# A change to a kernel

A Trainium2 kernel in raw Bass. Each change is traced through the code before it is run; then its result is given, and at the end why.

## The inputs

From the reference program:

~~~python
D_MODEL = 2048
BATCH = 1
SEQ = 256
DEPTH = 1
CHUNK = 64
EPS = 1e-6
GLA_HEADS = 4
GLA_WIDTH = D_MODEL // 2
GLA_DV = GLA_WIDTH // GLA_HEADS
GLA_DK = GLA_DV // 2
GLA_QK = GLA_HEADS * GLA_DK
GLA_GATE_RANK = 16
GLA_TAU = 16.0
MLSTM_HEADS = 4
MLSTM_WIDTH = D_MODEL - GLA_WIDTH
MLSTM_DV = MLSTM_WIDTH // MLSTM_HEADS
MLSTM_DK = MLSTM_DV // 2
MLSTM_QK = MLSTM_HEADS * MLSTM_DK
CONV_WIDTH = 4
IN_SPLITS = (GLA_QK, GLA_QK, GLA_WIDTH, GLA_WIDTH, GLA_GATE_RANK,
             MLSTM_QK, MLSTM_QK, MLSTM_WIDTH, MLSTM_WIDTH, MLSTM_HEADS, MLSTM_HEADS)
IN_COLS = sum(IN_SPLITS)
PEER_HEADS = 8
N_KEYS = 128
N_EXPERTS = N_KEYS * N_KEYS
PEER_QDIM = 256
PEER_TOPK = 16
PEER_BLOCK = 128
PLE_DIM = 256
kernel_name = "hybrid_gla_mlstm_peer_ple"
_drawn_inputs = setup_inputs
def setup_inputs(seed: int = 0) -> dict:
    key = jax.random.key(seed)
    ks = jax.random.split(key, 24)
    f32 = jnp.float32
    def nrm(k, shape, scale):
        return jax.random.normal(k, shape, f32) * scale
    def gain(k, shape):
        return 1.0 + 0.02 * jax.random.normal(k, shape, f32)
    return {
        "x": nrm(ks[0], (BATCH, SEQ, D_MODEL), 1.0),
        "p": nrm(ks[1], (DEPTH, BATCH, SEQ, PLE_DIM), 1.0),
        "norm_mix": gain(ks[2], (DEPTH, D_MODEL)),
        "w_in": nrm(ks[3], (DEPTH, D_MODEL, IN_COLS), D_MODEL ** -0.5),
        "gla_gate_up": nrm(ks[4], (DEPTH, GLA_GATE_RANK, GLA_QK), GLA_GATE_RANK ** -0.5),
        "gla_gate_bias": nrm(ks[5], (DEPTH, GLA_QK), 0.1),
        "gla_norm": gain(ks[6], (DEPTH, GLA_WIDTH)),
        "mlstm_conv_w": nrm(ks[7], (DEPTH, CONV_WIDTH, 2 * MLSTM_QK), CONV_WIDTH ** -0.5),
        "mlstm_conv_b": nrm(ks[8], (DEPTH, 2 * MLSTM_QK), 0.02),
        "mlstm_igate_bias": nrm(ks[9], (DEPTH, MLSTM_HEADS), 0.1),
        "mlstm_fgate_bias": 3.0 + 3.0 * jax.random.uniform(ks[10], (DEPTH, MLSTM_HEADS), f32),
        "mlstm_norm": gain(ks[11], (DEPTH, MLSTM_WIDTH)),
        "w_out": nrm(ks[12], (DEPTH, GLA_WIDTH + MLSTM_WIDTH, D_MODEL), (GLA_WIDTH + MLSTM_WIDTH) ** -0.5),
        "norm_ffn": gain(ks[13], (DEPTH, D_MODEL)),
        "peer_query": nrm(ks[14], (DEPTH, D_MODEL, PEER_HEADS * PEER_QDIM), D_MODEL ** -0.5),
        "peer_sub_keys": nrm(ks[15], (DEPTH, PEER_HEADS, 2, N_KEYS, PEER_QDIM // 2), (PEER_QDIM // 2) ** -0.5),
        "peer_u": nrm(ks[16], (DEPTH, N_EXPERTS, D_MODEL), D_MODEL ** -0.5),
        "peer_v": nrm(ks[17], (DEPTH, N_EXPERTS, D_MODEL), 0.5),
        "norm_ple": gain(ks[18], (DEPTH, D_MODEL)),
        "w_ple": nrm(ks[19], (DEPTH, PLE_DIM, D_MODEL), PLE_DIM ** -0.5),
        "w_ple_gate": nrm(ks[20], (DEPTH, D_MODEL, D_MODEL), D_MODEL ** -0.5),
        "norm_final": gain(ks[21], (D_MODEL,)),
    }
def setup_inputs(seed=0):
    import zlib
    import numpy as np
    out = dict(_drawn_inputs(seed))
    spreads = {}
    factors = {'gla_norm': 24.06,
     'mlstm_conv_b': 3.103,
     'mlstm_igate_bias': 64.0,
     'mlstm_norm': 26.463,
     'norm_ple': 200.0,
     'norm_final': 21.194,
     'norm_ffn': 9.271}
    for name, (base, spread) in spreads.items():
        noise = np.random.default_rng([zlib.crc32(name.encode()), seed]).standard_normal(out[name].shape)
        drawn = base * np.exp(spread * noise) if base else spread * noise
        out[name] = __import__('jax').numpy.asarray(drawn.astype(out[name].dtype))
    for name, factor in factors.items():
        out[name] = (out[name] * factor).astype(out[name].dtype)
    return out
~~~

## The kernel

This version passes the check below. Parts that the changes do not touch are left out, as marked.

~~~python
from contextlib import ExitStack
import concourse.bass as bass
from concourse import mybir
F32 = mybir.dt.float32
F32R = mybir.dt.float32r
BF16 = mybir.dt.bfloat16
I32 = mybir.dt.int32
U32 = mybir.dt.uint32
U8 = mybir.dt.uint8
ALU = mybir.AluOpType
ACT = mybir.ActivationFunctionType
AXX = mybir.AxisListType.X
P = 128
def build(nc, x, p, norm_mix, w_in, gate_up, gate_bias, gla_norm, conv_w, conv_b, ig_bias, fg_bias,
          mlstm_norm, w_out, norm_ffn, peer_query, sub_keys, peer_u, peer_v, norm_ple, w_ple,
          w_ple_gate, norm_final, out):
    _, S, D = x.shape
    NB = S // P
    KT = D // P
    CW = 512
    NQ = 4
    KQ = KT // NQ
# ... lines 23 to 30 left out
    CONV = conv_w.shape[1]
    PH, NK = sub_keys.shape[1], sub_keys.shape[3]
    TOPK = 16
    G = NB * PH
    PLE = p.shape[3]
    LEVELS = P.bit_length() - 1
    DEEP = 4
# ... lines 38 to 43 left out
    NA = (GLR + GATES - C2) // CW
    ND = D // CW
    gB, gG = NA, NA + ND
# ... lines 47 to 50 left out
    with ctx:
        KB = 1024
        def at(name, shape, dt, off):
            return nc.alloc_sbuf_tensor_at(name, shape, dt, offset=off)
        base, top = 16512, 229344
        used = [base]
        def next_to(name, shape, dt):
# ... lines 58 to 61 left out
            t = at(name, shape, dt, used[0])
            used[0] += (size + 31) // 32 * 32
            return t
# ... lines 65 to 80 stand in the diff
        NPAR = 4 * KT + 4 + CONV * 8 + 8
        par = next_to("par", [P, NPAR], F32)
        mask = next_to("mask", [P, LEVELS + 1, P], U8)
        cbias = next_to("cbias", [P, P], F32)
        zero16 = next_to("zero16", [P, CW], BF16)
        diag = next_to("diag", [P, DEEP, P], F32)
        stat = next_to("stat", [P, 64], F32)
        nwt = next_to("nwt", [P, 8], F32)
        scope = used[0]
        pM, pG, pP, pF, pB, pC, pCB = 0, KT, 2 * KT, 3 * KT, 4 * KT, 4 * KT + 4, 4 * KT + 4 + 8 * CONV
# ... lines 91 to 98 left out
        tfp = next_to("tfp", [P, 2, KT // 2, P], F32)
# ... lines 100 to 123 left out
        off_tq = used[0]
        t_q = next_to("t_q", [P, KT, S], F32)
        wple = at("wple", [P, PLE // P, D], F32, off_tq)
# ... lines 127 to 132 stand in the diff
        hn = u_ring[:, 2:4, :]
        off_qt = used[0]
        qt = next_to("qt", [P, 4, S], F32)
        pin = at("pin", [P, NB, PLE], F32, off_qt)
        pt = at("pt", [P, PLE // P, S], F32, off_qt + 2 * KB)
# ... lines 138 to 153 left out
        idxu = next_to("idxu", [P, 2, TOPK], U32)
        idxv = next_to("idxv", [P, 2, TOPK], U32)
# ... lines 156 to 159 left out
        wgt = next_to("wgt", [P, TOPK], F32)
        tick = next_to("tick", [P, 2 * TOPK + 8], F32)
# ... lines 162 to 166 left out
        acc = [pair("acc0"), pair("acc1")]
        mix = [pair("mix0"), pair("mix1")]
# ... lines 169 to 172 left out
        keys_in, nffn_in, nfin_in, p_in, wple_in = (sem(n) for n in ("keys_in", "nffn_in", "nfin_in", "p_in", "wple_in"))
        raw_in = [sem(f"raw_in{q}") for q in range(NQ)]
        hi_done, lo_done, slice_used = sem("hi_done"), sem("lo_done"), sem("slice_used")
# ... lines 176 to 179 left out
        tf_ready, thi_done, tlo_done = sem("tf_ready"), sem("thi_done"), sem("tlo_done")
        ssq_ready, var_ready, sqrt_ready = sem("ssq_ready"), sem("var_ready"), sem("sqrt_ready")
        src_ready = sem("src_ready")
# ... lines 183 to 195 left out
        score_ready, score_taken = sem("score_ready"), sem("score_taken")
        rs_ready = sem("rs_ready")
        xn2_ready, h_ready, h_chunk = sem("xn2_ready"), sem("h_ready"), sem("h_chunk")
        idx_ready, idx_taken, idx_moved = sem("idx_ready"), sem("idx_taken"), sem("idx_moved")
        u_in = [sem(f"u_in{i}") for i in range(DEEP)]
        v_in = [sem(f"v_in{i}") for i in range(DEEP)]
        v_free_dve = sem("v_free_dve")
        u_free, v_free = sem("u_free"), sem("v_free")
        top_ready, gelu_ready, w_ready, diag_ready = sem("top_ready"), sem("gelu_ready"), sem("w_ready"), sem("diag_ready")
        exp_ready = sem("exp_ready")
        peer_ready, peer_taken = sem("peer_ready"), sem("peer_taken")
        pt_ready, ple_ready, gate_ready, gate_last = sem("pt_ready"), sem("ple_ready"), sem("gate_ready"), sem("gate_last")
# ... lines 208 to 214 left out
        names += ["pt"] + [f"pl{c}" for c in range(ND)] + [f"tG{i}" for i in range(4)]
        M = {n: i for i, n in enumerate(names)}
# ... lines 217 to 222 stand in the diff
        def free_sem(name):
            return mix_free[M[name] % 2]
        def take_mix(pe, name):
            m = M[name]
            if m >= n_before_peer and m < n_before_peer + 2:
                pe.wait_ge(peer_taken, 1)
            elif m >= 2:
                pe.wait_ge(mix_free[m % 2], m // 2)
# ... lines 231 to 233 left out
        def src_blocks(phase):
            return {"A": h, "B": y, "G": h}[phase]
        def part(t, phase, i):
# ... lines 237 to 254 stand in the diff
            return acc[1][:, (hh % 2) * CW:(hh % 2 + 1) * CW]
        def qt_of(hh):
            return qt[:, 2 * (hh % 2):2 * (hh % 2) + 2, :]
        with nc.Block() as block:
            @block.sync
            def _(sp):
                for b in range(NB):
                    sp.dma_start(h[:, b, :], x[0, b * P:(b + 1) * P, :]).then_inc(x_in[b], 16)
                sp.wait_ge(par_in, 16 * 8)
                sp.wait_ge(wsm_in, 32)
                def stream(w, g0, n, col0):
                    quarter = slices(w)
                    def chunk(g, col):
                        for q in range(NQ):
                            if not (isinstance(g, int) and g == 0):
                                sp.wait_ge(lo_done, g * NQ + q - NQ + 1)
# ... lines 271 to 283 left out
                def query_slice_used(c, q):
                    if q == NQ - 1:
                        sp.wait_ge(q_ready, 2 * c + 2)
                    else:
                        sp.wait_ge(q_used, c * (NQ - 1) + q + 1)
                quarter = slices(peer_query[0])
                for c in range(ND):
                    for q in range(NQ):
                        if c == 0:
                            sp.wait_ge(lo_done, (gG - 1) * NQ + q + 1)
                        else:
                            query_slice_used(c - 1, q)
                        sp.dma_start(raw[:, q, :, :], quarter[q][:, :, c * CW:(c + 1) * CW]).then_inc(raw_in[q], 16)
# ... lines 297 to 303 stand in the diff
                sp.dma_start(nrow[:, :], norm_final.partition_broadcast(P)).then_inc(nfin_in, 16)
                stream(w_ple_gate[0], gG + 1, ND - 1, CW)
                for b in range(NB):
                    sp.wait_ge(out_ready[b], 1)
                    sp.dma_start(out[0, b * P:(b + 1) * P, :], hn[:, b, :]).then_inc(out_done, 16)
                sp.wait_ge(out_done, 16 * NB)
            @block.gpsimd
            def _(pool):
                nc.gpsimd.memset(ident[:, :], 0.0)
                pool.drain()
                nc.gpsimd.affine_select(out=ident[:, :], in_=ident[:, :], compare_op=ALU.not_equal, fill=1.0,
                                        base=0, pattern=[[-1, P]], channel_multiplier=1)
# ... lines 316 to 323 left out
                nc.gpsimd.affine_select(out=cbias[:, :], in_=cbias[:, :], compare_op=ALU.is_ge, fill=BIG,
                                        base=0, pattern=[[1, P]], channel_multiplier=-1)
                nc.gpsimd.affine_select(out=sel[:, :, :], in_=sel[:, :, :], compare_op=ALU.not_equal, fill=1.0,
                                        base=0, pattern=[[-1, H], [0, P]], channel_multiplier=1)
                pool.drain().then_inc(const_ready, 1)
                pool.wait_ge(tlo_done, 8)
# ... lines 330 to 333 left out
                nc.gpsimd.tensor_copy(i16[:, :], ti[:, 0, :]).then_inc(const_ready, 1)
                u_rows, v_rows = peer_u[0], peer_v[0]
# ... lines 336 to 342 stand in the diff
                        nc.gpsimd.tensor_copy(idxv[:, e, :], idxu[:, 1 - e, :]).then_inc(idx_moved, 1)
                    if up:
                        pool.wait_ge(idx_ready, g + 1)
                        tock(1)
                        nc.gpsimd.tensor_copy(idxu[:, e, :], idxn[:, :]).then_inc(idx_taken, 1)
                        pool.wait_ge(idx_taken, g + 1)
                        tock(2)
# ... lines 350 to 357 stand in the diff
                            pool.wait_ge(u_free, g * TOPK + k + 1)
                            nc.gpsimd.tensor_tensor(tick[:, 2 * k:2 * k + 1], tick[:, 2 * TOPK + 4:2 * TOPK + 5], tick[:, 2 * TOPK + 5:2 * TOPK + 6], ALU.add)
                            nc.gpsimd.indirect_dma_start(
                                u_ring[:, k % DEEP, :], None, u_rows,
# ... lines 362 to 373 stand in the diff
                                bass.IndirectOffsetOnAxis(idxv[:, e, k:k + 1], 0)).then_inc(v_in[k % DEEP], 16)
                nc.gpsimd.memset(tick[:, :], 0.0)
# ... lines 376 to 388 stand in the diff
                    act.activation(junk, src, ACT.Square, accum_out=stat[:, 2 * phase_no + b:2 * phase_no + b + 1]).then_inc(ssq_ready, 1)
                def rms_sqrt(n, lo, hi):
                    act.wait_ge(var_ready, n)
                    act.activation(stat[:, 16 + lo:16 + hi], stat[:, 8 + lo:8 + hi], ACT.Sqrt).then_inc(sqrt_ready, 1)
                def t_hi_part(phase, items=range(4)):
                    no = PH_NO[phase]
                    for i in items:
                        act.wait_ge(tf_ready, 4 * no + i + 1)
                        act.activation(part(tokens_of(phase)[0], phase, i), staged(phase, i), ACT.Copy).then_inc(thi_done, 1)
# ... lines 398 to 413 stand in the diff
                rows(pG, gla_norm.rearrange("a (k p) -> (a k) p", p=P), KT // 2)
                rows(pG + KT // 2, mlstm_norm.rearrange("a (k p) -> (a k) p", p=P), KT // 2)
                rows(pP, norm_ple.rearrange("a (k p) -> (a k) p", p=P), KT)
# ... lines 417 to 479 left out
                def act_slot(s):
# ... lines 481 to 485 left out
                    if s in (18, 19):
                        act.drain()
                        act.wait_ge(const_ready, 1)
                        for c in range((s - 18) * H, (s - 17) * H):
                            ins = act.activation(conv[:, c, :], cin[:, c, 0:S], ACT.Identity, bias=par[:, pCB + c:pCB + c + 1],
                                                 scale=par[:, pC + c:pC + c + 1])
# ... lines 492 to 534 left out
                def softmax_top(g):
                    act.wait_ge(top_ready, g + 1)
                    act.activation(ex[:, :], topc[:, :], ACT.Exp, bias=esm[:, 0:1], accum_out=esm[:, 1:2]).then_inc(exp_ready, 1)
                def gelu_of(g):
                    act.wait_ge(u_free, DEEP + TOPK * (g + 1))
                    act.activation(act_a[:, :], dots[:, :], ACT.Gelu_apprx_tanh).then_inc(gelu_ready, 1)
                def diags(g, picks=range(TOPK)):
                    if picks[0] == 0:
                        act.wait_ge(w_ready, g + 1)
                    for k in picks:
                        act.wait_ge(v_free, g * TOPK + k + 1)
                        act.activation(diag[:, k % DEEP, :], ident[:, :], ACT.Copy, scale=wgt[:, k:k + 1]).then_inc(diag_ready, 1)
                def take_ple(c):
                    wait_mix(act, f"pl{c}")
                    act.activation(ple_tile(c), mix_of(f"pl{c}")[:, :].rearrange("p (b n) -> p b n", b=NB), ACT.Copy).then_inc(free_sem(f"pl{c}"), 1)
# ... lines 550 to 553 left out
                gelu_of(0)
                for g in range(1, 1 + PH - EARLY):
                    softmax_top(g)
# ... lines 557 to 586 stand in the diff
                    act.wait_ge(slice_used, NQ * (gG + c + 1))
                    for b in range(NB):
                        ins = act.activation(gt[:, c % 2, b, :], acc_view(gG + c)[:, b, :], ACT.Sigmoid, scale=stat[:, 20 + b:21 + b])
                    ins.then_inc(acc_free[(gG + c) % 2], 1)
# ... lines 591 to 600 stand in the diff
                            rms_sqrt(4, 4, 6)
                        if q == 1 and g == gG + 1:
# ... lines 603 to 608 left out
                act.wait_ge(slice_used, NQ * (gG + ND))
                for b in range(NB):
                    act.activation(gt[:, (ND - 1) % 2, b, :], acc_view(gG + ND - 1)[:, b, :], ACT.Sigmoid,
                                   scale=stat[:, 20 + b:21 + b]).then_inc(gate_last, 1)
# ... lines 613 to 619 left out
            def _(dve):
# ... lines 621 to 638 left out
                def t_scale(phase, gain, i):
                    name = f"t{phase}{i}"
                    dve.drain()
                    wait_mix(dve, name)
                    dst = staged(phase, i)
                    n, w = dst.shape[1], dst.shape[2]
                    first = gain + (4 * i if phase == "Q" else 8 * item(phase, i)[1])
                    w_done = tq_ready if phase == "Q" else tf_ready
                    V.tensor_tensor(dst, mix_of(name)[:, :].rearrange("p (k t) -> p k t", t=w),
                                    par[:, first:first + n].unsqueeze(2).to_broadcast([P, n, w]), ALU.mult).then_inc(free_sem(name), 1)
                    dve.drain().then_inc(w_done, 1)
                def t_lo_part(phase, i):
                    dve.wait_ge(thi_done, 4 * PH_NO[phase] + i + 1)
                    hi, lo = tokens_of(phase)
                    V.tensor_tensor(part(lo, phase, i), staged(phase, i), part(hi, phase, i).bitcast(F32),
                                    ALU.subtract).then_inc(tlo_done, 1)
# ... lines 655 to 664 stand in the diff
                dve.drain().then_inc(v_free, DEEP)
                wait_mix(dve, "par")
                V.tensor_copy(par[:, :], mix_of("par")[:, 0:NPAR]).then_inc(free_sem("par"), 1)
                dve.drain()
                for b in range(NB):
                    rms_scale(b + 1, b + 1, b, b + 1)
                    V.tensor_scalar(diag[:, b, :], ident[:, :], stat[:, 16 + b:17 + b], None, ALU.mult).then_inc(src_ready, 1)
# ... lines 672 to 976 left out
                def current_top(g):
                    V.tensor_copy(topc[:, :], cv[:, :])
                    V.tensor_scalar(esm[:, 0:1], cv[:, 0:1], -1.0, None, ALU.mult)
                    dve.drain().then_inc(top_ready, 1)
                def products(g, b, picks=range(TOPK), select=None):
                    for k in picks:
                        dve.wait_ge(u_in[k % DEEP], 16 * (TOPK // DEEP) * g + 16 * (k // DEEP + 1))
                        V.tensor_tensor_reduce(out=u_ring[:, k % DEEP, :], in0=u_ring[:, k % DEEP, :], in1=xn2[:, b, :],
                                               scale=1.0, scalar=0.0, op0=ALU.mult, op1=ALU.add,
                                               accum_out=dots[:, k:k + 1]).then_inc(u_free, 1)
                        if select is not None and k < STAGES:
                            top_k_stage(select, k)
                def weights(g):
                    dve.wait_ge(exp_ready, g + 1)
                    V.reciprocal(esm[:, 2:3], esm[:, 1:2])
                    dve.drain()
                    dve.wait_ge(gelu_ready, g + 1)
                    V.scalar_tensor_tensor(wgt[:, :], ex[:, :], esm[:, 2:3], act_a[:, :], ALU.mult, ALU.mult).then_inc(w_ready, 1)
# ... lines 995 to 1019 left out
                def add_half(b, pairs, i):
# ... lines 1021 to 1023 left out
                    dve.drain().then_inc(src_ready, 1)
                def one_group(g, b, more=()):
# ... lines 1026 to 1029 left out
                        take_scores(hh)
                    weights(g)
                one_group(1, 0, (4, 5))
# ... lines 1033 to 1079 stand in the diff
                        dve.wait_ge(nfin_in, 16)
                    dve.drain()
                    V.tensor_tensor(hn[:, :, cols], h[:, :, cols], nrow[:, cols].unsqueeze(1).to_broadcast([P, NB, CW]), ALU.mult)
                def add_ple(c):
# ... lines 1084 to 1087 left out
                    dve.drain()
                    hv = h[:, :, c * CW:(c + 1) * CW]
# ... lines 1090 to 1096 stand in the diff
                            dve.drain().then_inc(rs_ready, 1)
                        if q == 2 and g > gG:
                            add_ple(g - gG - 1)
                            gain_of(g - gG - 1)
                cols = slice((ND - 1) * CW, D)
                for b in range(NB):
# ... lines 1103 to 1106 left out
                    V.tensor_tensor(h[:, b, cols], h[:, b, cols], gb, ALU.add).then_inc(h_ready, 1)
# ... lines 1108 to 1115 left out
            def _(pe):
                T = nc.tensor
                def transposes(phase, items=range(4)):
                    src = src_blocks(phase)
                    for i in items:
# ... lines 1121 to 1127 stand in the diff
                            if phase == "A":
                                ins = T.matmul(o, src[:, b, kt * P:(kt + 1) * P], diag[:, b, :], start=True, stop=True)
                            else:
                                ins = T.transpose(o, src[:, b, kt * P:(kt + 1) * P], ident[:, :])
                        ins.then_inc(mix_ready, 1)
# ... lines 1133 to 1152 stand in the diff
                        for c in range(CW // P):
                            for n, (w, a) in enumerate(((w_hi, t_hi), (w_hi, t_lo), (w_lo, t_hi))):
                                ins = T.matmul(acc[set_no][:, c * S:(c + 1) * S], w[:, s_slot, k, c * P:(c + 1) * P], a[:, kt, :],
                                               start=(kt == 0 and n == 0 and c % 2 == 0), stop=(kt == KT - 1 and n == 2),
                                               skip_group_check=True)
                    ins.then_inc(slice_used, 1)
# ... lines 1159 to 1165 stand in the diff
                pe.wait_ge(par_in, 16 * 8)
                T.transpose(mix_of("par")[:, 0:NPAR], stack[:, :], ident[0:NPAR, 0:NPAR]).then_inc(mix_ready, 1)
                transposes("A")
                pe.wait_ge(tlo_done, 2)
# ... lines 1170 to 1342 left out
                for b, pairs in enumerate((mix, acc)):
                    if b == 1:
                        pe.wait_ge(score_taken, PH)
                    if b == 0:
                        for i in range(2):
                            last = max(m for m in range(n_before_peer) if m % 2 == i)
                            pe.wait_ge(mix_free[i], last // 2 + 1)
# ... lines 1350 to 1358 stand in the diff
                                               v_ring[:, k % DEEP, j * CW:(j + 1) * CW], start=False, stop=False, skip_group_check=True)
                            ins.then_inc(v_free, 1)
                            if between is not None:
                                between(k)
                    def query_between(g):
                        def between(k):
                            if g < PH - EARLY:
                                query(EARLY + g, (k,))
                            if g > 0 and k == 1:
                                scores(EARLY + g - 1)
                        return between
# ... lines 1370 to 1376 stand in the diff
                        pe.wait_ge(p_in, 16)
                        for bb in range(NB):
                            for k in range(PLE // P):
# ... lines 1380 to 1386 stand in the diff
                                pe.wait_ge(wple_in, 16)
                            for bb in range(NB):
                                for k in range(PLE // P):
# ... lines 1390 to 1420 stand in the diff
def kernel(**inputs):
    import numpy as _np
# ... lines 1423 to 1436 left out
~~~

## The check

Each version is built for the chip and then run in the instruction-level simulator with its race detector on. The run must end, and the outputs must be finite and agree with the reference within bounds. A version can fail by a data race, a semaphore race, a deadlock, NaN or inf, wrong values, a read of memory that it has not written, or a refusal by the build. The simulator fills memory that was never written with NaN and refuses most reads of bytes that still belong to an earlier tile.

## Change 1, to the kernel above

~~~diff
--- before.py
+++ after.py
@@ -65,16 +65,14 @@
         h = next_to("h", [P, NB, D], F32)
         t_hi = next_to("t_hi", [P, KT, S], F32R)
         t_lo = next_to("t_lo", [P, KT, S], F32R)
-        w_hi_gate = at("w_hi_gate", [P, 2, KQ, CW], F32R, base + 16 * KB)
-        w_lo_gate = at("w_lo_gate", [P, 2, KQ, CW], F32R, base + 32 * KB)
+        t_hi_gate = at("t_hi_gate", [P, KT, S], F32R, base + 16 * KB)
+        t_lo_gate = at("t_lo_gate", [P, KT, S], F32R, base + 32 * KB)
         sc = at("sc", [P, G, 2 * NK], F32, base + 16 * KB)
         raw = next_to("raw", [P, NQ, KQ, CW], F32)
         off_w = used[0]
         w_hi = next_to("w_hi", [P, 2, KQ, CW], F32R)
         w_lo = next_to("w_lo", [P, 2, KQ, CW], F32R)
         v_ring = at("v_ring", [P, DEEP, D], F32, off_w)
-        t_hi_gate = at("t_hi_gate", [P, KT, S], F32R, off_w)
-        t_lo_gate = at("t_lo_gate", [P, KT, S], F32R, off_w + 16 * KB)
         conv = at("conv", [P, 2 * H, S], F32, used[0])
         nrow = next_to("nrow", [P, D], F32)
         ident = next_to("ident", [P, P], F32)
@@ -127,6 +125,10 @@
         off_u = used[0]
         u_ring = next_to("u_ring", [P, DEEP, D], F32)
         keys = at("keys", [P, 2 * PH, P], F32, off_u)
+        gate_at = [off_tq, off_w, off_w + 16 * KB]
+        wg_hi = [at(f"wg_hi{i}", [P, KQ, CW], F32R, o) for i, o in enumerate(gate_at)]
+        wg_lo = [at(f"wg_lo{i}", [P, KQ, CW], F32R, o + 8 * KB) for i, o in enumerate(gate_at)]
+        tfp_gate = at("tfp_gate", [P, 2, KT // 2, P], F32, scope + 8 * KB)
         gt = at("gt", [P, 2, NB, CW], F32, off_u)
         ple01 = at("ple01", [P, 2, NB, CW], F32, scope)
         junk_g = [xn2[:, 1, :], u_ring[:, 1, :]]
@@ -217,6 +219,8 @@
         def ple_tile(c):
             return (ple01 if c < 2 else ple23)[:, c % 2, :, :]
         def mix_of(name):
+            if name in ("tG2", "tG3"):
+                return acc[int(name[-1]) - 2]
             return mix[M[name] % 2]
         def wait_mix(eng, name):
             eng.wait_ge(mix_ready, M[name] + 1)
@@ -237,18 +241,22 @@
             b, kh = item(phase, i)
             return t[:, kh * 8:kh * 8 + 8, b * P:(b + 1) * P]
         def staged(phase, i):
-            return t_q[:, 4 * i:4 * i + 4, :] if phase == "Q" else tfp[:, i % 2, :, :]
-        dve_picks = range(DEEP - 1, TOPK, DEEP)
-        pe_picks = [k for k in range(TOPK) if k not in dve_picks]
-        def free_before(k):
-            return DEEP + (G - 1) * TOPK + pe_picks.index(k - DEEP) + 1
+            return t_q[:, 4 * i:4 * i + 4, :] if phase == "Q" else (tfp_gate if phase == "G" else tfp)[:, i % 2, :, :]
+        dve_picks = range(1, TOPK, 2)
+        pe_picks = range(0, TOPK, 2)
+        last_rows = [(False, 0), (False, 1), (True, 0), (False, 2), (True, 1), (False, 3), (True, 2), (False, 4),
+                     (True, 3), (False, 5), (True, 4), (False, 6), (True, 5), (True, 6), (True, 7), (False, 7)]
         L0 = 11
         PH_NO = {"A": 0, "B": 1, "G": 2}
         EARLY = 6
         def tokens_of(phase):
             return (t_hi_gate, t_lo_gate) if phase == "G" else (t_hi, t_lo)
-        def weights_of(s):
-            return (w_hi_gate, w_lo_gate) if s >= NQ * gG else (w_hi, w_lo)
+        def high_of(s):
+            return wg_hi[(s - NQ * gG) % 3][:, :, :] if s >= NQ * gG else w_hi[:, s % 2, :, :]
+        def low_of(s):
+            return wg_lo[(s - NQ * gG) % 3][:, :, :] if s >= NQ * gG else w_lo[:, s % 2, :, :]
+        def acc_of(g):
+            return (mix + acc)[g - gG] if g >= gG else acc[g % 2]
         def q_bank(hh):
             return acc[0][:, (hh % 2) * CW:(hh % 2 + 1) * CW]
         def score_bank(hh):
@@ -297,7 +305,7 @@
                 quarter = slices(w_ple_gate[0])
                 for q in range(NQ):
                     if q == NQ // 2:
-                        sp.wait_ge(v_in[DEEP - 1], 16 * (TOPK // DEEP) * G)
+                        sp.wait_ge(v_in[DEEP - 1], 16 * ((TOPK // DEEP) * (G - 1) + len(pe_picks) // DEEP))
                     query_slice_used(ND - 1, q)
                     sp.dma_start(raw[:, q, :, :], quarter[q][:, :, 0:CW]).then_inc(raw_in[q], 16)
                 sp.wait_ge(xn2_ready, NB)
@@ -336,7 +344,7 @@
                 def tock(i):
                     c = 2 * TOPK + i
                     nc.gpsimd.tensor_tensor(tick[:, c:c + 1], tick[:, c + 4:c + 5], tick[:, c + 4:c + 5], ALU.add)
-                def step(g, e, up, down, lead=0, last=False):
+                def step(g, e, up, down, lead=0):
                     if down:
                         pool.wait_ge(idx_taken, g)
                         tock(0)
@@ -350,8 +358,6 @@
                     if down:
                         pool.wait_ge(idx_moved, g)
                         tock(3)
-                    if lead:
-                        pool.dma_start(wple[:, :, :], w_ple[0].rearrange("(k p) n -> p k n", p=P)).then_inc(wple_in, 16)
                     for i in range(TOPK + lead):
                         if up and i < TOPK:
                             k = i
@@ -362,12 +368,7 @@
                                 bass.IndirectOffsetOnAxis(idxu[:, e, k:k + 1], 0)).then_inc(u_in[k % DEEP], 16)
                         if down and i >= lead:
                             k = i - lead
-                            if not last or k < DEEP:
-                                pool.wait_ge(v_free, (g - 1) * TOPK + k + 1)
-                            elif k in dve_picks:
-                                pool.wait_ge(v_free_dve, k // DEEP)
-                            else:
-                                pool.wait_ge(v_free, free_before(k))
+                            pool.wait_ge(v_free, (g - 1) * TOPK + k + 1)
                             nc.gpsimd.tensor_tensor(tick[:, 2 * k + 1:2 * k + 2], tick[:, 2 * TOPK + 4:2 * TOPK + 5], tick[:, 2 * TOPK + 5:2 * TOPK + 6], ALU.add)
                             nc.gpsimd.indirect_dma_start(
                                 v_ring[:, k % DEEP, :], None, v_rows,
@@ -376,13 +377,35 @@
                 pool.drain()
                 step(0, 0, True, False)
                 step(1, 1, True, True)
-                with pool.Fori(2, G - 2, 2) as g:
+                with pool.Fori(2, PH, 2) as g:
                     step(g, 0, True, True)
                     step(g + 1, 1, True, True)
+                pool.wait_ge(score_ready, PH)
                 pool.dma_start(pin[:, :, :], p[0, 0].rearrange("(b q) n -> q b n", q=P)).then_inc(p_in, 16)
+                pool.dma_start(wple[:, :, :], w_ple[0].rearrange("(k p) n -> p k n", p=P)).then_inc(wple_in, 16)
+                with pool.Fori(PH, G - 2, 2) as g:
+                    step(g, 0, True, True)
+                    step(g + 1, 1, True, True)
                 step(G - 2, 0, True, True)
                 step(G - 1, 1, True, True, lead=2)
-                step(G, 0, False, True, last=True)
+                pool.wait_ge(idx_taken, G)
+                tock(0)
+                nc.gpsimd.tensor_copy(idxv[:, 0, :], idxu[:, 1, :]).then_inc(idx_moved, 1)
+                pool.wait_ge(idx_moved, G)
+                tock(3)
+                for for_pe, j in last_rows:
+                    k = (pe_picks if for_pe else dve_picks)[j]
+                    if for_pe:
+                        pool.wait_ge(v_free, (G - 1) * TOPK + j + 1)
+                    elif j < DEEP:
+                        pool.wait_ge(u_free, G * TOPK + j + 1)
+                    else:
+                        pool.wait_ge(v_free_dve, j - DEEP + 1)
+                    nc.gpsimd.tensor_tensor(tick[:, k:k + 1], tick[:, 2 * TOPK + 4:2 * TOPK + 5], tick[:, 2 * TOPK + 5:2 * TOPK + 6], ALU.add)
+                    ring, landed = (v_ring, v_in) if for_pe else (u_ring, u_in)
+                    nc.gpsimd.indirect_dma_start(
+                        ring[:, j % DEEP, :], None, v_rows,
+                        bass.IndirectOffsetOnAxis(idxv[:, 0, k:k + 1], 0)).then_inc(landed[j % DEEP], 16)
             @block.scalar
             def _(act):
                 def rms_square(src, junk, phase_no, b):
@@ -398,16 +421,18 @@
                 def split_hi(s):
                     g, q = s // NQ, s % NQ
                     act.wait_ge(raw_in[q], 16 * (g + 1 + (ND if g >= gG else 0)))
-                    if s >= 2:
+                    if s >= NQ * gG + 3:
+                        act.wait_ge(slice_used, s - 2)
+                    elif 2 <= s < NQ * gG:
                         act.wait_ge(slice_used, s - 1)
-                    act.activation(weights_of(s)[0][:, s % 2, :, :], raw[:, q, :, :], ACT.Copy).then_inc(hi_done, 1)
+                    act.activation(high_of(s), raw[:, q, :, :], ACT.Copy).then_inc(hi_done, 1)
                 def copy_out(g, dst, func, scale=1.0):
                     act.wait_ge(slice_used, NQ * (g + 1))
                     act.activation(dst, acc_view(g), func, scale=scale).then_inc(acc_free[g % 2], 1)
                 def acc_view(g):
                     if g < 4:
                         return acc[g % 2][:, :].rearrange("p (s t) -> p s t", t=S)
-                    return acc[g % 2][:, :].rearrange("p (b n) -> p b n", n=CW)
+                    return acc_of(g)[:, :].rearrange("p (b n) -> p b n", n=CW)
                 def rows(dst0, vec, n):
                     act.dma_start(stack[dst0:dst0 + n, :], vec).then_inc(par_in, 16)
                 rows(pM, norm_mix.rearrange("a (k p) -> (a k) p", p=P), KT)
@@ -557,30 +582,36 @@
                     diags(g - 1)
                     take_query(EARLY + g - 1)
                     gelu_of(g)
-                with act.Fori(1 + PH - EARLY, G - 1) as g:
+                with act.Fori(1 + PH - EARLY, G - 2) as g:
                     softmax_top(g)
                     diags(g - 1)
                     gelu_of(g)
-                softmax_top(G - 1)
-                diags(G - 2, range(0, 4))
+                softmax_top(G - 2)
+                diags(G - 3, range(0, 4))
                 for c in range(ND - 1):
-                    diags(G - 2, range(4 * c + 4, 4 * c + 8))
+                    diags(G - 3, range(4 * c + 4, 4 * c + 8))
                     if c < ND - 2:
                         take_ple(c)
-                gelu_of(G - 1)
+                gelu_of(G - 2)
                 take_ple(ND - 2)
                 take_ple(ND - 1)
                 act.drain().then_inc(ple_ready, ND)
+                softmax_top(G - 1)
+                diags(G - 2)
+                gelu_of(G - 1)
                 act.wait_ge(w_ready, G)
-                for k in pe_picks:
-                    act.wait_ge(v_free, (G - 1) * TOPK + k + 1 if k < DEEP else free_before(k))
-                    act.activation(diag[:, k % DEEP, :], ident[:, :], ACT.Copy, scale=wgt[:, k:k + 1]).then_inc(diag_ready, 1)
-                split_hi(NQ * gG)
+                for j, k in enumerate(pe_picks):
+                    if j == 4:
+                        t_hi_part("G", (0, 1))
+                    if j == 5:
+                        split_hi(NQ * gG)
+                    act.wait_ge(v_free, (G - 1) * TOPK + j + 1)
+                    act.activation(diag[:, j % DEEP, :], ident[:, :], ACT.Copy, scale=wgt[:, k:k + 1]).then_inc(diag_ready, 1)
+                act.wait_ge(v_free, DEEP + (G - 1) * TOPK + 6)
                 split_hi(NQ * gG + 1)
                 act.wait_ge(peer_ready, NB)
-                act.wait_ge(v_free_dve, len(dve_picks))
-                t_hi_part("G", (0, 1))
                 t_hi_part("G", (2, 3))
+                split_hi(NQ * gG + 2)
                 def gate(c):
                     if c >= 2:
                         act.wait_ge(h_ready, 2 * NB + c - 1)
@@ -591,10 +622,11 @@
                     act.drain().then_inc(gate_ready, 1)
                 for g in range(gG, gG + ND):
                     for q in range(NQ):
-                        if g * NQ + q >= NQ * gG + 2:
+                        if g * NQ + q >= NQ * gG + 3:
                             split_hi(g * NQ + q)
                         if (g, q) == (gG, 2):
                             act.wait_ge(h_ready, 2 * NB)
+                            act.wait_ge(tlo_done, 12)
                             for b in range(NB):
                                 rms_square(h[:, b, :], junk_g[b], 2, b)
                         if (g, q) == (gG, 3):
@@ -655,10 +687,11 @@
                 def split_lo(s):
                     q = s % NQ
                     dve.wait_ge(hi_done, s + 1)
-                    if s >= 2:
+                    if s >= NQ * gG + 3:
+                        dve.wait_ge(slice_used, s - 2)
+                    elif 2 <= s < NQ * gG:
                         dve.wait_ge(slice_used, s - 1)
-                    hi, lo = weights_of(s)
-                    V.tensor_tensor(lo[:, s % 2, :, :], raw[:, q, :, :], hi[:, s % 2, :, :].bitcast(F32),
+                    V.tensor_tensor(low_of(s), raw[:, q, :, :], high_of(s).bitcast(F32),
                                     ALU.subtract).then_inc(lo_done, 1)
                 dve.wait_ge(const_ready, 1)
                 dve.drain().then_inc(u_free, DEEP)
@@ -1033,47 +1066,57 @@
                 for hh in range(EARLY, PH):
                     one_group(hh - EARLY + 2, 0, (hh,))
                 for b in range(NB):
-                    with dve.Fori(max(b * PH, PH - EARLY + 2), (b + 1) * PH - 2 * (b == NB - 1)) as g:
+                    with dve.Fori(max(b * PH, PH - EARLY + 2), (b + 1) * PH - 3 * (b == NB - 1)) as g:
                         one_group(g, b)
                 dve.drain()
-                current_top(G - 2)
+                current_top(G - 3)
                 add_half(0, mix, 0)
                 add_half(0, mix, 1)
                 dve.drain().then_inc(h_ready, 1)
                 dve.drain().then_inc(peer_taken, 1)
+                products(G - 3, NB - 1, select=G - 2)
+                weights(G - 3)
+                dve.drain()
+                current_top(G - 2)
+                wait_mix(dve, "pt")
+                V.tensor_copy(pt[:, :, :], mix_of("pt")[:, 0:2 * S].rearrange("p (k t) -> p k t", t=S)).then_inc(free_sem("pt"), 1)
+                dve.drain().then_inc(pt_ready, 1)
                 products(G - 2, NB - 1, select=G - 1)
                 weights(G - 2)
                 dve.drain()
                 current_top(G - 1)
-                wait_mix(dve, "pt")
-                V.tensor_copy(pt[:, :, :], mix_of("pt")[:, 0:2 * S].rearrange("p (k t) -> p k t", t=S)).then_inc(free_sem("pt"), 1)
-                dve.drain().then_inc(pt_ready, 1)
                 products(G - 1, NB - 1)
                 weights(G - 1)
-                def add_row(k):
-                    dve.wait_ge(v_in[k % DEEP], 16 * (TOPK // DEEP) * (G - 1) + 16 * (k // DEEP + 1))
-                    V.scalar_tensor_tensor(h[:, 1, :], v_ring[:, k % DEEP, :], wgt[:, k:k + 1], h[:, 1, :],
+                def add_row(j):
+                    k = dve_picks[j]
+                    dve.wait_ge(u_in[j % DEEP], 16 * ((TOPK // DEEP) * G + j // DEEP + 1))
+                    V.scalar_tensor_tensor(h[:, 1, :], u_ring[:, j % DEEP, :], wgt[:, k:k + 1], h[:, 1, :],
                                            ALU.mult, ALU.add).then_inc(v_free_dve, 1)
                     dve.drain()
                 dve.drain()
-                for k in dve_picks:
-                    if k == dve_picks[-2]:
-                        t_scale("G", pP, 0)
-                        t_scale("G", pP, 1)
-                    if k == dve_picks[-1]:
-                        split_lo(NQ * gG)
-                        split_lo(NQ * gG + 1)
-                    add_row(k)
+                add_row(0)
+                add_row(1)
+                t_scale("G", pP, 0)
+                t_scale("G", pP, 1)
+                add_row(2)
+                add_row(3)
+                t_lo_part("G", 0)
+                t_lo_part("G", 1)
+                add_row(4)
+                split_lo(NQ * gG)
+                add_row(5)
+                add_row(6)
+                split_lo(NQ * gG + 1)
+                add_row(7)
                 add_half(1, acc, 0)
-                t_lo_part("G", 0)
                 add_half(1, acc, 1)
                 dve.drain().then_inc(h_ready, 1)
                 dve.drain().then_inc(peer_taken, 1)
-                t_lo_part("G", 1)
                 t_scale("G", pP, 2)
                 t_scale("G", pP, 3)
                 t_lo_part("G", 2)
                 t_lo_part("G", 3)
+                split_lo(NQ * gG + 2)
                 def gain_of(c):
                     cols = slice(c * CW, (c + 1) * CW)
                     if c == 0:
@@ -1090,7 +1133,7 @@
                     V.tensor_tensor(hv, hv, gv_, ALU.add).then_inc(h_ready, 1)
                 for g in range(gG, gG + ND):
                     for q in range(NQ):
-                        if g * NQ + q >= NQ * gG + 2:
+                        if g * NQ + q >= NQ * gG + 3:
                             split_lo(g * NQ + q)
                         if (g, q) == (gG, 3):
                             rms_scale(4, 6, 4, 6)
@@ -1121,7 +1164,8 @@
                         name = f"t{phase}{i}"
                         b, kh = item(phase, i)
                         pe.wait_ge(src_ready, {"A": b, "B": NB + kh, "G": 2 * NB + 2 * b + kh}[phase] + 1)
-                        take_mix(pe, name)
+                        if name not in ("tG2", "tG3"):
+                            take_mix(pe, name)
                         for k in range(8):
                             kt = kh * 8 + k
                             o = mix_of(name)[:, k * P:(k + 1) * P]
@@ -1133,20 +1177,22 @@
                 def begin_chunk(set_no, uses):
                     if uses is not None:
                         pe.wait_ge(acc_free[set_no], uses)
-                def token_slice(set_no, s_slot, q, lo_count, blocks=range(NB)):
-                    t_hi, t_lo = tokens_of("G" if lo_count > NQ * gG else "B")
-                    w_hi, w_lo = weights_of(lo_count - 1)
+                def token_slice(q, lo_count, blocks=range(NB)):
+                    hi, lo = tokens_of("G" if lo_count > NQ * gG else "B")
+                    w_high, w_low = high_of(lo_count - 1), low_of(lo_count - 1)
+                    into = acc_of((lo_count - 1) // NQ)
                     pe.wait_ge(lo_done, lo_count)
                     for k in range(KQ):
                         kt = q * KQ + k
                         for b in blocks:
                             tok = slice(b * P, (b + 1) * P)
-                            for n, (a, w) in enumerate(((t_hi, w_hi), (t_hi, w_lo), (t_lo, w_hi))):
-                                ins = T.matmul(acc[set_no][:, b * CW:(b + 1) * CW], a[:, kt, tok], w[:, s_slot, k, :],
+                            for n, (a, w) in enumerate(((hi, w_high), (hi, w_low), (lo, w_high))):
+                                ins = T.matmul(into[:, b * CW:(b + 1) * CW], a[:, kt, tok], w[:, k, :],
                                                start=(kt == 0 and n == 0), stop=(kt == KT - 1 and n == 2))
                     if blocks[-1] == NB - 1:
                         ins.then_inc(slice_used, 1)
-                def column_slice(set_no, s_slot, q, lo_count):
+                def column_slice(q, lo_count):
+                    set_no, s_slot = (lo_count - 1) // NQ % 2, q % 2
                     pe.wait_ge(lo_done, lo_count)
                     for k in range(KQ):
                         kt = q * KQ + k
@@ -1159,7 +1205,7 @@
                 def chunk(g, kind, after=None):
                     begin_chunk(g % 2, g // 2 if g >= 2 else None)
                     for q in range(NQ):
-                        kind(g % 2, (g * NQ + q) % 2, q, g * NQ + q + 1)
+                        kind(q, g * NQ + q + 1)
                         if after is not None:
                             after(g * NQ + q)
                 pe.wait_ge(const_ready, 1)
@@ -1350,9 +1396,9 @@
                     for i in range(2):
                         for j in range(2):
                             T.matmul(pairs[i][:, j * CW:(j + 1) * CW], zero16[:, 0:P], zero16[:, :], start=True, stop=False, skip_group_check=True)
-                    def down(g, picks, last=False, between=None):
+                    def down(g, picks, between=None):
                         for k in picks:
-                            pe.wait_ge(diag_ready, g * TOPK + (pe_picks.index(k) if last else k) + 1)
+                            pe.wait_ge(diag_ready, g * TOPK + k + 1)
                             pe.wait_ge(v_in[k % DEEP], 16 * (TOPK // DEEP) * g + 16 * (k // DEEP + 1))
                             for j in range(4):
                                 ins = T.matmul(pairs[j // 2][:, (j % 2) * CW:(j % 2 + 1) * CW], diag[:, k % DEEP, :],
@@ -1370,7 +1416,7 @@
                     if b == 0:
                         for g in range(PH - EARLY + 1):
                             down(g, range(TOPK), between=query_between(g))
-                    with pe.Fori(b * PH + (PH - EARLY + 1) * (b == 0), (b + 1) * PH - 2 * (b == NB - 1)) as g:
+                    with pe.Fori(b * PH + (PH - EARLY + 1) * (b == 0), (b + 1) * PH - 3 * (b == NB - 1)) as g:
                         down(g, range(TOPK))
                     if b == NB - 1:
                         take_mix(pe, "pt")
@@ -1380,7 +1426,7 @@
                                 ins = T.transpose(mix_of("pt")[:, k * S + bb * P:k * S + (bb + 1) * P], pin[:, bb, k * P:(k + 1) * P], ident[:, :])
                         ins.then_inc(mix_ready, 1)
                         for c in range(ND):
-                            down(G - 2, range(4 * c, 4 * c + 4))
+                            down(G - 3, range(4 * c, 4 * c + 4))
                             take_mix(pe, f"pl{c}")
                             if c == 0:
                                 pe.wait_ge(pt_ready, 1)
@@ -1390,31 +1436,28 @@
                                     ins = T.matmul(mix_of(f"pl{c}")[:, bb * CW:(bb + 1) * CW], pt[:, k, bb * P:(bb + 1) * P],
                                                    wple[:, k, c * CW:(c + 1) * CW], start=(k == 0), stop=(k == PLE // P - 1))
                             ins.then_inc(mix_ready, 1)
-                        down(G - 1, pe_picks[:6], last=True)
+                        down(G - 2, range(TOPK))
                         transposes("G", (0, 1))
-                        down(G - 1, pe_picks[6:], last=True)
+                        down(G - 1, range(0, 6))
+                        pe.wait_ge(tlo_done, 10)
+                        token_slice(0, NQ * gG + 1, blocks=(0,))
+                        down(G - 1, range(6, 8))
                     for i in range(2):
                         for j in range(2):
                             ins = T.matmul(pairs[i][:, j * CW:(j + 1) * CW], zero16[:, 0:P], zero16[:, :], start=False, stop=True, skip_group_check=True)
                     ins.then_inc(peer_ready, 1)
-                for q in range(2):
-                    pe.wait_ge(tlo_done, 9)
-                    pe.wait_ge(src_ready, 2 * NB + 3)
-                    token_slice(gG % 2, q, q, gG * NQ + q + 1, blocks=(0,))
-                    transposes("G", (2 + q,))
+                token_slice(1, NQ * gG + 2, blocks=(0,))
+                transposes("G", (2, 3))
                 pe.wait_ge(tlo_done, 11)
                 for q in range(2):
-                    token_slice(gG % 2, q, q, gG * NQ + q + 1, blocks=(1,))
+                    token_slice(q, NQ * gG + q + 1, blocks=(1,))
                 pe.wait_ge(tlo_done, 12)
                 for q in range(2, NQ):
-                    token_slice(gG % 2, q % 2, q, gG * NQ + q + 1)
-                pe.wait_ge(peer_taken, 2)
+                    token_slice(q, NQ * gG + q + 1)
                 for c in range(1, ND):
                     g = gG + c
-                    if c >= 2:
-                        begin_chunk(g % 2, g // 2)
                     for q in range(NQ):
-                        token_slice(g % 2, q % 2, q, g * NQ + q + 1)
+                        token_slice(q, g * NQ + q + 1)
 _INS = ['x', 'p', 'norm_mix', 'w_in', 'gla_gate_up', 'gla_gate_bias', 'gla_norm', 'mlstm_conv_w', 'mlstm_conv_b',
         'mlstm_igate_bias', 'mlstm_fgate_bias', 'mlstm_norm', 'w_out', 'norm_ffn', 'peer_query', 'peer_sub_keys',
         'peer_u', 'peer_v', 'norm_ple', 'w_ple', 'w_ple_gate', 'norm_final']
~~~

### Trace

1. The hunks in order.
- Aliases: `t_hi_gate`/`t_lo_gate` move to base+16K/+32K. New `wg_hi`/`wg_lo` are three slots at `off_tq`, `off_w`, `off_w+16K`. `tfp_gate` sits at scope+8K.
- Helpers: `mix_of` sends tG2/tG3 to `acc[0]`/`acc[1]`; `staged`, `dve_picks` (odd), `pe_picks` (even), `last_rows`, `high_of`, `low_of`, `acc_of` change.
- SP: the `v_in[3]` count changes.
- Pool: `p`/`wple` loads move after group 7 behind `score_ready`; the last group is rewritten to use both rings.
- ACT: split waits, one more peeled group, reordered tail, an added `tlo_done` wait.
- DVE: the same peel, `add_row` from `u_ring`, new order of splits and scales.
- PE: `token_slice` signature and target, tG2/tG3 without `take_mix`, a new tail order.

Constants: G=16, TOPK=16, DEEP=4, NQ=4, ND=4, NB=2, PH=8.

2. Overlays at base. `h` is 16 KiB, `t_hi` and `sc` (16·256·4 = 16 KiB) share +16K, and `t_lo` is at +32K. Can `t_hi_gate` overwrite `sc` too early? ACT writes it after `tf_ready` 9. DVE gives that after the last selection (`products(G - 2, ..., select=G - 1)`) and a drain. The last `sc` reader precedes it on DVE, so the order holds.

3. Weight slots. `wg_*[0]` covers 16 KiB at `off_tq`, which is `wple`. Its last readers are the pl3 matmuls; ACT passes `take_ple(ND - 1)`, which waits for pl3's `mix_ready`, before `split_hi(NQ*gG)`. `wg_hi[1]`/`wg_lo[1]` are `v_ring` slots 0 and 1. The last rows there are j=4 and j=5. ACT waits `v_free >= DEEP + 240 + 6` = 250, which is six downs of group 15 done. Slots 2 and 3 (`wg[2]`) are filled after `peer_ready` 2, when all downs are done. Each low half follows `hi_done`.

4. Reuse: slice 4gG+3 returns to slot 0 and needs `slice_used` 4gG+1, and `s - 2` is that. Slice 0 bumps `slice_used` only with `blocks=(1,)`, so block 0's early matmuls cannot release the slot. Slices 0, 1 and 2 have fresh slots, so their missing `slice_used` wait loses nothing.

5. Earlier `wple` and `pin`. `wple` overlays `t_q`, and `pin` overlays `qt`. Are the last query and score matmuls over? Query 7 runs in group 1 and `scores(7)` in group 2; the Pool waits `score_ready` 8 after issuing step 7. The increments of `score_ready` are in lines left out; the name and the sibling wait `score_taken, PH` fit one per head. PE matmuls complete in program order by the Trainium skill's TensorE page, so the earlier reads are complete. Nothing for groups 0 to 2 waits on these loads, so no cycle arises.

6. Last index copy. The removed step was `step(16, 0, False, True)`: it moved `idxu[:, 1, :]` into `idxv[:, 0, :]`. The replacement does that same move. `idx_taken` reaches 16; `idx_moved` is 15 from steps 1 to 15 plus 1, so the wait for G=16 is met. `tick` has 40 columns; k runs to 15 and the sources are 36 and 37. All were memset.

7. V rows in `u_ring`. Slot j was last read and written by product k=12+j of group 15. After it `u_free` = 4+240+13+j = 257+j, and the Pool waits `256 + j + 1`. For j≥4 it waits `v_free_dve` j−3, which is `add_row(j-4)` done. DVE waits `u_in` 16·(64+j//4+1); products used exactly 64 increments per slot. For `v_ring`, j=0 waits 241 = 4+224+13, group 14's k=12 down. j=4 waits 245, group 15's first down. `v_in[3]` ends at 60+2 = 62 increments, matching SP's wait.

8. Peeled groups. The DVE loop ends at group 12, then 13, 14, 15 by hand. The ACT loop runs 3..13 with `diags(g-1)`, then `diags` 13, 14 and the even picks of 15. The PE loop ends at 12, then 13, 14, 15. Is `wgt` overwritten under ACT? `weights(15)` waits `gelu_ready` 16, and ACT issues `gelu_of(15)` after `diags(14)` on its strict FIFO. `act_a`, `ex` and `dots` are likewise held by `u_free`, `top_ready` and `gelu_ready`.

9. Does `gelu_of(14)` wait in a cycle? It needs u row 15 of group 14, behind v row 14 of group 13 on the Pool, which needs `down(13, 10)`. Its diagonals are issued before that gelu. pl0 needs `pt_ready`, given after `weights(13)`; pl1 needs the pt copy; pl2 and pl3 need `take_ple(0)` and `take_ple(1)`, also before it. No cycle.

10. The tail as a wait graph. DVE `add_row(0)`, `(1)` need rows issued early. `t_scale` 0 and 1 need tG0/tG1, which PE writes before `down(15)`, after `take_ple(2)`/`(3)`. ACT at j=4 takes `t_hi_part` 0 and 1; `split_hi` comes at j=5, before diagonal 5. Pool: `(False,6)` needs `add_row(2)`, `(True,5)` needs down 1, `(True,7)` down 3, `(False,7)` `add_row(3)`; none needs PE's `token_slice`. PE's slice 0 needs `lo_done` 4gG+1, after `add_row(4)`, whose row needs only `add_row(0)`. Downs 6 and 7 follow; ACT's 250 is met by down 5, and DVE's `split_lo(+1)` then passes. The graph is acyclic.

11. PSUM. Slice 0 writes `mix[0]` under `tlo_done` 10: A and B give 8, G's first two parts give 10, so DVE has read tG0 and tG1. The peer sums are in `acc`, other banks. tG2 enters `acc[0]` at `src_ready` 7, after `add_half(1, acc, 0)` and its drain; tG3 enters `acc[1]` at 8. Chunk gG+2 writes `acc[0]` after `tlo_done` 12, past tG2's read. With four separate pairs, dropping `begin_chunk` and `peer_taken` 2 leaves no unguarded reuse. Start flags come once per bank, at kt=0, and block 0's sum is not interleaved with another group in its bank.

12. `tfp_gate` at scope+8K: `xn2`'s address is left out, as is `ple23`'s. DVE writes the buffer after its last product and a drain, so if it lies over `xn2[:, 1, :]` the read is done. ACT's junk write into `xn2[:, 1, :]` gained `act.wait_ge(tlo_done, 12)`, which follows the last `tfp_gate` read. `ple01` ends at scope+8K exactly. Rewriting index 0 for tG2 follows `t_lo_part("G", 0)`, which waited for ACT's read.

13. `gt` (slot 0), `hn` (slots 2, 3) and the junk in slot 1 overlay `u_ring`; ACT's writes come after `tlo_done` 12 directly or through `slice_used`, past `add_row(7)`. Operands: `w[:, k, :]` fits the 3-D slots; F32R is still written by ACT Copy and DVE subtract; `column_slice`'s `q % 2` equals the old slot.

14. Weighing: every changed count met its producer, and no cycle or unordered overlay appeared in printed lines. The riskiest new access is the `wg_hi[1]` write over `v_ring` slot 0, closed by `act.wait_ge(v_free, DEEP + (G - 1) * TOPK + 6)`. What remains is the hidden placement of `ple23` and scope buffers, a possible data race. The forecast is a pass.

Verdict before the run: it passes the check (chance of passing: 77 in 100).

### Result

The version passed the check. It also gave the right result on a Trainium2 chip.

## Why change 1 passed

A near version failed with a data race:

~~~text
RaceCondition: Single-core race (core 0)
WRITE(v_ring_58) without proper synchronization with prior op WRITE(wg_hi1_104) which is Activation instruction #449, but this WRITE is only synchronized with Activation instructions through #442. The current op is SDMA packets on SWDGE queue 0 (qPoolDynamic) engines 0,1,2,3,4,5,6,7,8,9,10,11,12,13,14,15 (#510 on engine 0).
Prior Instruction I-2776 : ACT Activation wait:S[raw_in0]>=336 out=[dt.float32r@wg_hi1_104_set:[[2048, 128], [1, 2048]]] in=[dt.float32@raw_55_set:[[8192, 128], [1, 2048]], 0, 1, 0] func=ActivationFunctionType.Copy  update:S[hi_done]++1
[cut]
~~~

From that version to this one (the hunks that bear on the fault; 4 others are left out):

~~~diff
--- before.py
+++ after.py
@@ -253,7 +253,7 @@
             return (t_hi_gate, t_lo_gate) if phase == "G" else (t_hi, t_lo)
         def high_of(s):
-            return wg_hi[s % 3][:, :, :] if s >= NQ * gG else w_hi[:, s % 2, :, :]
+            return wg_hi[(s - NQ * gG) % 3][:, :, :] if s >= NQ * gG else w_hi[:, s % 2, :, :]
         def low_of(s):
-            return wg_lo[s % 3][:, :, :] if s >= NQ * gG else w_lo[:, s % 2, :, :]
+            return wg_lo[(s - NQ * gG) % 3][:, :, :] if s >= NQ * gG else w_lo[:, s % 2, :, :]
         def acc_of(g):
             return (mix + acc)[g - gG] if g >= gG else acc[g % 2]
~~~

The first gate slice is split while the last expert rows are still being fetched: ACT runs `split_hi(NQ * gG)` at `j == 5`, before the diagonal for index 5, with no wait for `v_ring` to empty. It is safe only because `wg_hi[(s - NQ * gG) % 3]` sends it to slot 0, at `off_tq`, over `wple`, whose readers ACT has passed in `take_ple(ND - 1)`. The slice that goes to `wg_hi[1]` is the next one, behind `act.wait_ge(v_free, DEEP + (G - 1) * TOPK + 6)`.

The near version indexes by `s % 3`. Its message waits `raw_in0 >= 336`; 336/16 = 21 = g + 1 + 4, so g = 16 = `gG` and s = 64. 64 % 3 = 1, so that slice goes to `wg_hi1`, which covers `v_ring` slot 0. The Pool's queued row is likely j = 4: its DMA waits only for `v_free` 245 and nothing orders it with the ACT write.

The deciding rule comes from the code: the three regions become free at different times, so with `gate_at` in this order and the waits as they stand, slot numbers must start at the gate's first slice. The message confirms the pair of buffers.

The trace in hindsight. The forecast was right. Step 3 decided it: slot 0 for the first gate slice, slots 0 and 1 of `v_ring` only after 250 = 4 + 240 + 6.

The recount agrees: `v_free` 241, 245 and 250, `u_free` 257 + j, `v_in[3]` 62 increments, `tlo_done` 10.

Step 5 rested on unprinted increments of `score_ready`; step 11 on unprinted `item` and most of `add_half`; step 12 on unprinted addresses of `xn2` and `ple23`. The pass settles these doubts for the simulator, and the correct chip run agrees.

To carry over. When ring slots alias buffers that fall free at different times, compute the slot of the first slice from its absolute number and check that the region's last users are waited for before that slice is written.
